# A change to a kernel

A Trainium2 kernel in raw Bass. Each change is traced through the code before it is run; then its result is given, and at the end why.

## The inputs

From the reference program:

~~~python
D_MODEL = 1024
BATCH = 1
SEQ = 256
DEPTH = 2
HEAD_DIM = 64
N_A_LAYERS = DEPTH // 2
N_B_LAYERS = DEPTH - N_A_LAYERS
DIFF_HEADS = D_MODEL // (2 * HEAD_DIM)
DIL_GROUPS = ((128, 1), (512, 4), (2048, 16))
N_GROUPS = len(DIL_GROUPS)
DIL_HEADS = D_MODEL // HEAD_DIM
D_FF = 4 * D_MODEL
ROPE_THETA = 10000.0
BLOCK = 128
LAM_STD = 0.1
EPS = 1e-6
MEM_LEN = 256
CONV_WIDTH = 256
CONV_K = 3
RET_HEADS = 4
RET_QK_DIM = 64
RET_V_DIM = 128
RET_CHUNK = 128
RET_QK = RET_HEADS * RET_QK_DIM
RET_V = RET_HEADS * RET_V_DIM
ROPE_BASE = 10000.0
SG_GROUPS = 4
SG_GROUP_DIM = 64
SG_WIDTH = SG_GROUPS * SG_GROUP_DIM
SG_CHUNK = 128
N_BRANCH = 3
XA_HEADS = 4
XA_HEAD_DIM = D_MODEL // XA_HEADS
D_FF_2 = -(-8 * D_MODEL // (3 * 256)) * 256
IN_WIDTHS = (CONV_WIDTH, CONV_WIDTH, CONV_WIDTH,
             RET_QK, RET_QK, RET_V, RET_V,
             2 * SG_WIDTH,
             N_BRANCH * D_MODEL)
IN_COLS = int(sum(IN_WIDTHS))
_drawn_inputs = setup_inputs
def setup_inputs(seed=0):
    out = dict(first_inputs(seed))
    for name, value in second_inputs(seed + 1).items():
        if name != "x":
            out[name + "_2"] = value
    return out
def setup_inputs(seed=0):
    import zlib
    import numpy as np
    out = dict(_drawn_inputs(seed))
    spreads = {}
    factors = {'a_k_gain': 3.268,
     'a_lam_q1': 8.0,
     'a_sub_gain': 2.84,
     'kv_norm': 8.0,
     'kv_k_gain': 8.0,
     'b_norm': 8.0,
     'b_q_gain': 8.0,
     'norm_mix_2': 3.604,
     'ret_gn_2': 8.0,
     'sg_ln_2': 8.0,
     'norm_xa_2': 8.0,
     'norm_mem_2': 8.0,
     'norm_ffn_2': 5.353,
     'final_norm_2': 2.854}
    for name, (base, spread) in spreads.items():
        noise = np.random.default_rng([zlib.crc32(name.encode()), seed]).standard_normal(out[name].shape)
        drawn = base * np.exp(spread * noise) if base else spread * noise
        out[name] = __import__('jax').numpy.asarray(drawn.astype(out[name].dtype))
    for name, factor in factors.items():
        out[name] = (out[name] * factor).astype(out[name].dtype)
    return out
~~~

## The kernel

This version passes the check below. Parts that the changes do not touch are left out, as marked.

~~~python
import math
from contextlib import ExitStack
import numpy as np
import concourse.bass as bass
from concourse import mybir
from concourse.alu_op_type import AluOpType as ALU
ACT = mybir.ActivationFunctionType
F32, F32R, BF16, I32 = mybir.dt.float32, mybir.dt.float32r, mybir.dt.bfloat16, mybir.dt.int32
X = mybir.AxisListType.X
P = 128
EPS = 1e-6
RAW, SPLIT = 3, 3
# ... lines 13 to 19 left out
class Marks:
# ... lines 21 to 28 left out
    def mark(self, name, key=None, by=1):
        s = self.sem(name)
        self.count[name] += by
        if key is not None:
            assert key not in self.seen, key
            self.seen[key] = (name, self.count[name])
        return s, by
    def at(self, *key):
        if self.known is None:
            self.asked.add(key)
            return self.sem("unknown"), 1
        name, value = self.known[key]
        return self.sem(name), value
# ... lines 42 to 61 left out
def build(nc, a, a_c, out, known):
    S, D = a["x"].shape[1:]
    T = S // P
# ... lines 65 to 70 left out
    with ctx:
        M = Marks(nc, ctx, known)
        mark, at = M.mark, M.at
# ... lines 74 to 104 left out
        def take(*shape):
# ... lines 106 to 112 left out
            return v.rearrange(f"p ({names}) -> p {names}", **{f"d{i}": k for i, k in enumerate(shape)})
        ps = ctx.enter_context(nc.psum_tensor("ps", [P, 8, 512], F32))
# ... lines 115 to 119 left out
        rows, grow = [], {}
        for name, n in gain_rows(L2):
            grow[name] = len(rows)
            rows.extend([name] * n)
        N1 = grow["conv0"]
        N2 = len(rows) - N1
        assert N1 <= P and N2 <= P and len(rows) <= 160
        tiles = []
        def kxn(w, k0, kc, n0, n):
            return w[k0 * P:(k0 + kc) * P, n0:n0 + n].rearrange("(c p) n -> p c n", p=P)
        def chunk_tiles(w, n0):
            for k0 in (0, 4):
                tiles.append((4, 512, [(kxn(w, k0, 4, n0, 512), 0, 512)]))
        def wide_tile(w, k0):
            tiles.append((2, 1024, [(kxn(w, k0, 2, 0, 1024), 0, 1024)]))
# ... lines 135 to 153 left out
        def halves_tiles(w):
            for k0 in (0, 4):
                for n0 in (0, 512):
                    tiles.append((4, 512, [(kxn(w, k0, 4, n0, 512), 0, 512)]))
# ... lines 158 to 163 left out
        for half in range(2):
# ... lines 165 to 174 left out
        for l in range(L2):
# ... lines 176 to 185 left out
            for j in range(NG + 1):
                if j < NG:
                    for k0 in (0, 4):
                        tiles.append((4, 512, [(kxn(a["w1_2"][l], k0, 4, j * 256, 256), 0, 256),
                                               (kxn(a["w3_2"][l], k0, 4, j * 256, 256), 256, 256)]))
# ... lines 191 to 248 left out
        f_a, f_b, f_s, f_u, *f_low = [pnf[:, 512 * j:512 * (j + 1)].rearrange("p (k s) -> p k s", k=2) for j in range(6)]
        r_wide = pnf[:, 3072:3328].rearrange("p (t c) -> p t c", t=T)
        r_row = pnf[:, 3328:3328 + S]
# ... lines 252 to 259 left out
        same = {}
# ... lines 261 to 273 left out
        def bc(ap, axis, n):
            shape = list(ap.shape)
            return ap.unsqueeze(axis).to_broadcast(shape[:axis] + [n] + shape[axis:])
        def heads(ap, d=64):
            return ap.rearrange("p (h d) -> p h d", d=d)
        def settle(eng, ins, name, *key, by=1):
            ins.then_inc(*mark(name, key, by))
            eng.wait_ge(*at(*key))
# ... lines 282 to 317 left out
        def _(sp):
            for dst_ap, src, key in ((grows[0:N1, 0, :], a["rows"][0:N1], None), (grows[0:N2, 1, :], a["rows"][N1:N1 + N2], None),
                                     (ident[:], a_c["c_ident"], ("constants",))):
                sp.dma_start(dst_ap, src).then_inc(*mark("constants_loaded", key, 16))
            for m, (kc, cols, srcs) in enumerate(tiles):
# ... lines 323 to 326 left out
                if m < 2:
                    for t in range(T):
                        last = sp.dma_start(x[:, t, m * 512:(m + 1) * 512], a["x"][0, t * P:(t + 1) * P, m * 512:(m + 1) * 512])
                        last.then_inc(*mark(f"x_loaded{m}", ("xload", m) if t == T - 1 else None, 16))
# ... lines 331 to 335 left out
                for n, (src, c0, w) in enumerate(srcs):
# ... lines 337 to 347 left out
                if m == MB + 29:
                    sp.wait_ge(*at("b av", 0, 3))
                    sp.wait_ge(*at("mem turned stored"))
# ... lines 351 to 358 left out
        def _(pe):
            c = Walk()
            def transposes(srcs):
                u = c.tu
                if u >= 2 and bank_of(u) >= TB and bank_of(u) < SC:
                    pe.wait_ge(*at("T free", u - 2))
                for j, s in enumerate(srcs):
                    n = s.shape[0]
                    ins = pe.transpose(ps[0:s.shape[1], bank_of(u), j * P:j * P + n], s, ident[0:n, 0:n])
                ins.then_inc(*mark("transposed", ("T", u)))
                c.tu += 1
            def warm(n):
                for _ in range(n):
                    pe.transpose(ps[:, OB, 0:P], ident[:], ident[:])
            def turn(src, nk, ready):
                for g in range(nk // 2):
                    for key in ready(g):
                        pe.wait_ge(*at(*key))
                    transposes([src[:, t, k * P:(k + 1) * P] for k in (2 * g, 2 * g + 1) for t in range(T)])
            def tile(h, k0, banks, start, stop, turned=None, free=None, mid=None, early=None, by_block=False, event="T free"):
                m = c.m
                kc, cols, _ = tiles[m]
                hi, lo = h
                if m not in PARTS:
                    pe.wait_ge(*at("lo", m))
                n = min(512, cols)
                halves = range(cols // n)
                for outer in range(T) if by_block else halves:
                    for inner in halves if by_block else range(T):
                        t, half = (outer, inner) if by_block else (inner, outer)
# ... lines 389 to 396 stand in the diff
                            acc = ps[:, banks[t][half], 0:n]
                            wh, wl = whi[:, m % SPLIT, w:w + n], wlo[:, m % SPLIT, w:w + n]
                            xh, xl = hi[:, k0 + k, t * P:(t + 1) * P], lo[:, k0 + k, t * P:(t + 1) * P]
                            pe.matmul(acc, xh, wh, start=start and k == 0, stop=False)
                            pe.matmul(acc, xh, wl, start=False, stop=False)
                            ins = pe.matmul(acc, xl, wh, start=False, stop=stop and k == kc - 1)
                            if k == kc - 1:
                                ins.then_inc(*mark("products", ("acc", m, t, half)))
                            if m == 0 and t == 0 and k == 0:
                                x_half(0, 1)
                            if early is not None and t == half == 0 and k == kc - 1:
                                early()
                            if mid is not None and (half, t, k) == ((0, T - 1, kc // 2 - 1) if cols == n else (1, 0, kc - 1)):
                                mid()
                c.m += 1
            def chunk(h, turned=None, k0=0, k1=KD, hooks=(None, None), early=None, late=None):
                ch = c.ch
                free = (lambda t, half: ("acc free", ch - 1, t)) if ch else None
                for mid, first in zip(hooks, (early, late)):
                    if k0 < k1:
                        kc = tiles[c.m][0]
                        tile(h, k0, ACCB, k0 == 0, k0 + kc == KD, turned, free if k0 == 0 else None, mid, first)
                        k0 += kc
                if k0 == KD:
                    c.ch += 1
            tx = {}
# ... lines 423 to 467 left out
            def a_slot(n):
# ... lines 469 to 483 left out
                if n in MEM_TURNS:
                    half = MEM_TURNS[n]
                    turned_at["mem", half] = c.tu
                    turn(memr[:, :, half * 512:half * 512 + 512], 4, lambda g: [("mem scaled",)])
# ... lines 488 to 521 left out
            def b_av(half, p):
# ... lines 523 to 530 left out
                for t in range(T):
                    for j, (g, kb) in enumerate(((0, 0), (0, 1), (1, t), (2, t))):
                        for h in range(2):
                            d = p * P + 64 * h
                            ins = pe.matmul(ps[64 * h:64 * h + 64, TB + u % 2, t * P:(t + 1) * P], b_v[g][:, kb, d:d + 64],
                                            b_pT[t][:, h, j * P:(j + 1) * P], start=j == 0, stop=j == 3)
                ins.then_inc(*mark("transposed", ("T", u)))
                same[("b av", half, p)] = ("T", u)
                turned_at["b o", half, p] = u
                c.tu += 1
            def b_hook(hook):
                half, step, p, turned = b_steps(hook)
                if p is not None:
                    b_av(half, p)
                if step is not None:
                    b_scores(half, step)
                if turned is not None:
                    b_turn_p(half, turned)
                if hook in B_TURNS:
                    b_turn(*B_TURNS[hook])
            def up_chunk(turned=None, early=None, slot=None, n=0, mid=None, h=hT[0]):
                ch = c.ch
                hi, lo = h
                for k0 in (0, 4):
                    m = c.m
                    pe.wait_ge(*at("lo", m))
                    for nb in range(4):
# ... lines 558 to 565 stand in the diff
                            xh, xl = hi[:, k0 + k, :], lo[:, k0 + k, :]
                            pe.matmul(acc, wh, xh, start=k0 == k == nb % 2 == 0, stop=False)
                            pe.matmul(acc, wh, xl, start=False, stop=False)
                            ins = pe.matmul(acc, wl, xh, start=False, stop=k0 == 4 and k == 3 and nb % 2 == 1)
                        if nb % 2:
                            ins.then_inc(*mark("products", ("acc", m, nb // 2, 0)))
                        if early is not None and k0 == 0 and nb == 1:
                            early()
                        if mid is not None and nb == 1:
                            mid(n + k0 // 4)
                    c.m += 1
                    if k0 == 4:
                        c.ch += 1
                    if slot is not None:
                        slot(n + k0 // 4)
            def up_apart(banks, turned=None, early=None, second=False):
                ch = c.ch
                hi = hT[0][0]
                for k0 in (0, 4):
                    m = c.m
                    pe.wait_ge(*at("lo", m))
                    for nb in range(4):
# ... lines 588 to 595 stand in the diff
                        for k in range(4):
                            w = k * 512 + nb * P
                            ins = pe.matmul(ps[:, banks[nb], 0:S], wlo[:, m % SPLIT, w:w + P], hi[:, k0 + k, :], start=False,
                                            stop=k0 == 4 and k == 3)
                        if nb % 2:
                            ins.then_inc(*mark("products", ("acc", m, nb // 2, 0)))
                        if early is not None and k0 == 0 and nb == 1:
                            early()
                    c.m += 1
                c.ch += 1
            def mlp(v):
                G = FF // 512
                up_apart(UP_FIRST, tx[v], lambda: x_half(v, 1))
                for j in range(1, G + 1):
                    if j < G:
                        up_apart(UP_LATER, second=j == 1)
                    for i in range(2):
                        last = j == G and i == 1
                        pe.wait_ge(*at("up lo", v, j - 1, i))
                        tile(hT[1], 4 * ((j - 1) % 2) + 2 * i, DN, j == 1 and i == 0, last, None, None,
                             (lambda: x_half(v + 1, 0)) if last else None)
            pe.wait_ge(*at("constants"))
            transposes([grows[0:N1, 0, :]])
            transposes([grows[0:N2, 1, :]])
            warm(7)
            pe.wait_ge(*at("gains"))
            x_half(0, 0)
# ... lines 623 to 652 left out
            for n in range(B_PRODUCTS):
# ... lines 654 to 660 left out
                tile(hT[0] if kind == "q" else hT[1], 4 * (n % 2), ACCB, n % 2 == 0, n % 2 == 1,
                     tx[2] if n < 4 else None, free, None, in_tile, event="b in" if n < 2 else "T free")
# ... lines 663 to 697 left out
            for l in range(L2):
# ... lines 699 to 740 left out
                for gi in range(6):
# ... lines 742 to 751 left out
                    if gi == 3:
                        pe.wait_ge(*at("wsT", l))
                        for t in range(T):
# ... lines 755 to 759 left out
                            ins.then_inc(*mark("gated", ("sg", l, t)))
# ... lines 761 to 849 left out
                ins.then_inc(*mark("row_turned", ("r turned", l)))
                for j in range(1, NG + 1):
                    if j < NG:
                        up_apart(UP_LATER, second=j == 1)
                    pe.wait_ge(*at("ff lo", l, j - 1))
# ... lines 855 to 859 left out
        def _(act):
            c = Walk()
            sc = nc.scalar
            CP = ACT.Copy
            def split(m):
                if m >= NT:
                    return
                act.wait_ge(*at("landed", m))
                if m >= SPLIT:
                    act.wait_ge(*at("acc", m - SPLIT, T - 1, tiles[m - SPLIT][1] // 1024))
                sc.activation(whi[:, m % SPLIT, :], raw[:, m % RAW, :], CP).then_inc(*mark("hi_ready", ("hi", m)))
            def split_part(m, j):
                act.wait_ge(*at(*part_landed(m, j)))
                cols = part_of(m, j)
                sc.activation(whi[:, m, cols], raw[:, m, cols], CP).then_inc(*mark("hi_ready", part("hi", m, j)))
            def tick():
                split(c.m + AHEAD)
                c.m += 1
            def hi_of(dst, gain=None, n=512, by_place=False):
                u = c.tu
                act.wait_ge(*at("T", u))
                b = ps[:, bank_of(u), 0:n].rearrange("p (k s) -> p k s", s=S)
                if gain is None:
                    ins = sc.activation(dst, b, CP)
                else:
                    for j in range(2):
                        d, s = dst[:, j, :], b[:, j, :]
                        if by_place:
                            d, s = by_position(d), by_token(s)
                        ins = sc.activation(d, s, CP, scale=gain(j))
                ins.then_inc(*mark("hi_turned", ("T hi", u)))
                c.tu += 1
            def turn(nk, dst, gain=None, first=0, by_place=False):
                for g in range(nk // 2):
                    d = dst[0][:, first + 2 * g:first + 2 * g + 2, :]
                    hi_of(d, None if gain is None else (lambda j: gain(2 * g + j)), 512, by_place)
            def x_half(v, n):
                if v in XGAIN:
                    turn(4, hT[0], lambda k: gcol(XGAIN[v], 4 * n + k), 4 * n, v == 2)
            def kv_hi(n):
                for k in range(4 * n, 4 * n + 4):
                    u = turned_at["b x"] + k // 2
                    act.wait_ge(*at("b in", u))
                    ins = sc.activation(by_position(hT[1][0][:, k, :]), by_token(ps[:, bank_of(u), k % 2 * S:(k % 2 + 1) * S]), CP,
                                        scale=gcol("kv", k))
                    if k % 2:
                        ins.then_inc(*mark("hi_turned", ("kv hi", u)))
            def plain(dst, n=512):
                u = c.tu
                act.wait_ge(*at("T", u))
                b = ps[:, TB + u % 2, 0:n]
                if len(dst.shape) == 3:
                    b = b.rearrange("p (k s) -> p k s", k=dst.shape[1])
                sc.activation(dst, b, CP).then_inc(*mark("turned_a", ("T free", u)))
                c.tu += 1
            def skip(n=1):
                c.tu += n
            def stats(v, junk):
                for t in range(T):
# ... lines 919 to 930 left out
            def out_of_acc(fn, dst, rs=None, n=512, ts=range(T)):
                ch, m = c.ch, c.m - 1
                if rs is not None:
                    act.wait_ge(*at(*rs[1]))
                for t in ts:
                    act.wait_ge(*at("acc", m, t, 0))
                    scale = 1.0 if rs is None else rs[0][:, t:t + 1]
# ... lines 938 to 960 left out
            def b_out(half, p):
# ... lines 962 to 964 left out
                if half:
                    sc.activation(by_token(hT[1][0][:, 4 + p, :]), src, CP).then_inc(*mark("hi_turned", ("T hi", u)))
                else:
                    sc.activation(by_token(b_o[:, p, :]), src, CP).then_inc(*mark("turned_a", ("T free", u)))
            def b_hook(hook):
                half, step, p, turned = b_steps(hook)
                if p is not None:
                    b_out(half, p)
                if turned is not None:
                    c.tu = turned_at["b p", half, turned]
                    for h in range(1 if half else 2):
                        plain(b_pT[turned % 2][:, h, :])
                if step is not None:
# ... lines 978 to 992 left out
            def b_products(n):
                if n < B_PRODUCTS:
                    half, kind, g = b_chunk(n)
                    if kind == "v":
# ... lines 997 to 999 left out
                        for tt in range(T):
                            same[("b v", half, g, tt)] = ("acc free", c.ch - 1, tt)
# ... lines 1002 to 1009 left out
                elif n < B_PRODUCTS + 4:
# ... lines 1011 to 1016 left out
                    same[("mem keys", 1, k)] = ("acc free", c.ch, 1)
                    c.ch += 1
                else:
# ... lines 1020 to 1023 left out
                    same[("mem values", 1, k)] = ("acc free", c.ch - 1, 1)
# ... lines 1025 to 1032 left out
            def mlp(v, l):
                G = FF // 512
# ... lines 1035 to 1095 left out
            def a_products(n):
                if n < A_UNITS:
                    i, s = n // 6, n % 6 // 2
                    if s == 2:
                        out_of_acc(CP, lambda tt: vbuf[i][:, tt, :], rs_of(0))
                        for tt in range(T):
                            same[("v", i, tt)] = ("acc free", c.ch - 1, tt)
# ... lines 1103 to 1116 left out
                elif n < A_UNITS + 4:
# ... lines 1118 to 1122 left out
                    same[("mem keys", 0, k // 4)] = ("acc free", c.ch, 1)
                    c.ch += 1
                else:
                    k = (n - A_UNITS - 4) // 2
                    if k == 0:
                        act.wait_ge(*at("mem turned stored"))
                    out_of_acc(CP, lambda tt: vms[:, tt, 512 * k:512 * k + 512])
                    same[("mem values", 0, k)] = ("acc free", c.ch - 1, 1)
# ... lines 1131 to 1143 left out
            for n in range(A_OUT):
# ... lines 1145 to 1171 left out
                if n == 5:
# ... lines 1173 to 1176 left out
                    ins.then_inc(*mark("mem_scaled_a", ("mem scaled",)))
# ... lines 1178 to 1205 left out
            for l in range(L2):
                v = VMIX[l]
                rs = rs_of(v)
                for ci in range(5):
# ... lines 1210 to 1215 left out
                    for t in range(T):
                        same[("mix out", l, ci, t)] = ("acc free", c.ch - 1, t)
                    if ci == 2:
                        same[("zT", l)] = ("T free", c.tu + 1)
# ... lines 1220 to 1305 left out
                xexps(1)
                tick()
                xp_hi(0)
                xq_hi(2)
                xo_hi(0)
                xp_hi(1)
                xq_hi(3)
                c.ch += 2
                xo_hi(1)
                tick()
                xexps(2)
                xexps(3)
                xp_hi(2)
                xp_hi(3)
                tick()
                xo_hi(2)
                xo_hi(3)
                tick()
                tick()
                c.ch += 1
                c.tu = turned_at["xa end", l] - 2
                x_half(v + 2, 0)
                for j in range(NG + 1):
                    if j < NG:
                        if j:
                            tick()
                        else:
# ... lines 1333 to 1349 stand in the diff
                        c.ch += 1
                    if j:
                        tick()
                x_half(v + 3, 0)
            v = VMIX[L2 - 1] + 3
            for t in range(T):
                for n in range(2):
                    act.wait_ge(*at("x", v, t, n))
                    if t or n:
                        act.wait_ge(*(at("sumsq half", t, 0) if n else at("sumsq half", t - 1, 1)))
                    sc.activation(junk2[:, 0:512], x[:, t, n * 512:(n + 1) * 512], ACT.Square, scale=D ** -0.5,
                                  accum_out=st[:, 2 * t + n:2 * t + n + 1]).then_inc(*mark("sumsq", ("sumsq half", t, n)))
            act.wait_ge(*at("root", 0))
            for n in range(2):
                act.wait_ge(*at("gained", 0, n))
                part_ = fin[:, 0, n * 512:(n + 1) * 512]
                sc.activation(part_, part_, CP, scale=rsp[:, 0:1]).then_inc(*mark("final_ready_a", ("final", 0, n)))
            act.wait_ge(*at("root", 1))
            act.wait_ge(*at("gained", 1, 1))
            sc.activation(fin[:, 1, 512:1024], fin[:, 1, 512:1024], CP, scale=rsp[:, 1:2]).then_inc(
                *mark("final_ready_a", ("final", 1, 1)))
            assert c.m == NT
        @block.vector
        def _(dve):
            c = Walk()
            vec = nc.vector
            def split(m):
                if m >= NT:
                    return
                dve.wait_ge(*at("landed", m))
                dve.wait_ge(*at("hi", m))
                vec.tensor_tensor(wlo[:, m % SPLIT, :], raw[:, m % RAW, :], whi[:, m % SPLIT, :], ALU.subtract).then_inc(
                    *mark("lo_ready", ("lo", m)))
            def split_part(m, j):
                dve.wait_ge(*at(*part_landed(m, j)))
                dve.wait_ge(*at(*part("hi", m, j)))
                cols = part_of(m, j)
                vec.tensor_tensor(wlo[:, m, cols], raw[:, m, cols], whi[:, m, cols], ALU.subtract).then_inc(
                    *mark("lo_ready", part("lo", m, j)))
            def tick():
                split(c.m + AHEAD)
# ... lines 1391 to 1407 stand in the diff
                    hi, lo = [b[:, first + 2 * g:first + 2 * g + 2, :] for b in h]
                    lo_of(hi, lo, None if gain is None else (lambda j: gain(2 * g + j)), 512, by_place)
            def x_half(v, n):
                if v in XGAIN:
                    turn(4, hT[0], lambda k: gcol(XGAIN[v], 4 * n + k), 4 * n, v == 2)
            def kv_lo(n):
                for k in range(4 * n, 4 * n + 4):
                    u = turned_at["b x"] + k // 2
                    dve.wait_ge(*at("kv hi", u))
# ... lines 1417 to 1424 stand in the diff
                q_, i_, y_, t_ = [nw[:, j, 0:n] for j in range(4)]
                settle(dve, vec.tensor_scalar(q_, src, inv, EPS, ALU.mult, ALU.add), "rsqrt_steps", "rsq", key, 0)
                settle(dve, vec.tensor_scalar(i_.bitcast(I32), q_.bitcast(I32), 1, None, ALU.logical_shift_right),
                       "rsqrt_steps", "rsq", key, 1)
                settle(dve, vec.tensor_scalar(y_.bitcast(I32), i_.bitcast(I32), -1.0, float(RSQRT_SEED), ALU.mult, ALU.add),
                       "rsqrt_steps", "rsq", key, 2)
                for k in range(3):
                    settle(dve, vec.scalar_tensor_tensor(t_, y_, -0.5, y_, ALU.mult, ALU.mult), "rsqrt_steps", "rsq", key, 3 + 3 * k)
                    settle(dve, vec.tensor_tensor(i_, t_, q_, ALU.mult), "rsqrt_steps", "rsq", key, 4 + 3 * k)
                    ins = vec.scalar_tensor_tensor(dst_ if k == 2 else y_, i_, 1.5, y_, ALU.add, ALU.mult)
                    if k < 2:
                        settle(dve, ins, "rsqrt_steps", "rsq", key, 5 + 3 * k)
                ins.then_inc(*mark("rsqrt_done", key))
            def row_rms(v):
                for t in range(T):
                    dve.wait_ge(*at("sumsq", v, t))
                o = 2 * (v % 2)
                rsqrt(rst[:, o:o + T], st[:, 0:T], T, 1.0 / D, "rs", v)
            def begin(v):
                x_half(v, 1)
                tick()
                row_rms(v)
            def heads_rms(i, s):
                for t in range(T):
                    dve.wait_ge(*at("sq", i, s, t))
                if i or s:
# ... lines 1451 to 1454 left out
            def rotate_heads(i, s):
# ... lines 1456 to 1460 left out
                cos, sin = bc(tabs[:, 0, ti], 2, 8), bc(tabs[:, 1, ti], 2, 8)
# ... lines 1462 to 1465 left out
            def rotate_sums(i, s):
# ... lines 1467 to 1469 left out
                vec.tensor_tensor(v, v, bc(rqk[:, s], 3, 64), ALU.mult).then_inc(*mark("heads_rotated", ("rope", i, s)))
# ... lines 1471 to 1506 left out
            def scale_o(i):
                dve.wait_ge(*at("ro", i))
                for t in range(T):
                    o = heads(nat[:, t, 512 * i:512 * i + 512], P)
                    src = heads(ps[:, OB + t, :], P) if i else o
                    vec.tensor_tensor(o, src, bc(st[:, 48 + 4 * t:52 + 4 * t], 2, P), ALU.mult).then_inc(
# ... lines 1513 to 1530 left out
            def b_hook(hook, between=None):
                half, step, p, turned = b_steps(hook)
                if p is not None and half:
                    u = turned_at["b o", half, p]
                    dve.wait_ge(*at("T hi", u))
                    vec.tensor_tensor(by_token(hT[1][1][:, 4 + p, :]), by_position(ps[:, TB + u % 2, 0:S]),
                                      by_token(hT[1][0][:, 4 + p, :]), ALU.subtract).then_inc(*mark("lo_turned", ("T free", u)))
                if step is not None:
                    b_maxes(half, step)
                if between is not None:
                    between()
                if turned is not None and half:
                    u = turned_at["b p", half, turned] + 1
                    dve.wait_ge(*at("T", u))
                    vec.tensor_copy(b_pT[turned % 2][:, 1, :], ps[:, TB + u % 2, :]).then_inc(*mark("turned_v", ("T free", u)))
                if step is not None:
# ... lines 1547 to 1556 left out
            def add_chunk(v, n, m):
                for t in range(T):
# ... lines 1559 to 1561 left out
                    same[("acc free", c.ch, t)] = ("x", v, t, n)
# ... lines 1563 to 1571 left out
            def down_to_x(v, scale=None):
                def add_half(n):
                    for t in range(T):
                        dve.wait_ge(*at("acc", last, t, n))
                        xx = x[:, t, n * 512:(n + 1) * 512]
                        if scale is None:
# ... lines 1578 to 1581 left out
                last = c.m
# ... lines 1583 to 1586 left out
            def mlp(v, l):
                G = FF // 512
# ... lines 1589 to 1623 left out
            def rope_tables(first, last):
                cos_sin = csp if first else cs
                for ti in range(first, last):
                    g = gbc[:, ti]
                    vec.tensor_tensor(tabs[:, 0, ti], cos_sin[:, 0], bc(g, 1, T), ALU.mult)
                    vec.tensor_tensor(tabs[:, 1, ti, :, 0:32], cos_sin[:, 1, :, 0:32], bc(g[:, 32:64], 1, T), ALU.mult)
                    ins = vec.tensor_tensor(tabs[:, 1, ti, :, 32:64], cos_sin[:, 1, :, 32:64], bc(g[:, 0:32], 1, T), ALU.mult)
# ... lines 1631 to 1747 left out
            for l in range(L2):
# ... lines 1749 to 1785 left out
                for gi in range(6):
# ... lines 1787 to 1812 left out
                    if gi == 0:
# ... lines 1814 to 1816 left out
                        vec.tensor_tensor(wsT, ps[:, TB + u % 2, :].rearrange("p (g c) -> p g c", g=4), bc(tril, 1, 4), ALU.mult).then_inc(
                            *mark("spatial_ready", ("T free", u)))
                        same[("wsT", l)] = ("T free", u)
# ... lines 1820 to 1822 left out
                    if gi == 2:
                        for t in range(T):
# ... lines 1825 to 1829 left out
                            vec.tensor_tensor(o, o, bc(mean, 2, P), ALU.subtract).then_inc(*mark("gn_steps", ("ret centred", l, t)))
                    if gi == 3:
                        for t in range(T):
                            dve.wait_ge(*at("ret sq", l, t))
                        settle(dve, vec.tensor_reduce(st[:, 32:40].rearrange("p (t h) -> p t h", t=T),
                                                      rop.rearrange("p t (h d) -> p t h d", d=P), X, ALU.add), "gn_steps", "gn2", l)
                        rsqrt(st[:, 40:48], st[:, 32:40], 8, 1.0 / P, "rs gn", l)
                        dve.wait_ge(*at("rs gn", l))
                        for t in range(T):
                            o = heads(on[:, t, :], P)
                            settle(dve, vec.tensor_tensor(o, o, bc(st[:, 40 + 4 * t:44 + 4 * t], 2, P), ALU.mult), "gn_steps", "gn3", l, t)
                            vec.tensor_tensor(on[:, t, :], on[:, t, :], pn[:, t, 1792:2304], ALU.mult).then_inc(
                                *mark("ret_ready", ("on", l, t)))
                        for t in range(T):
                            dve.wait_ge(*at("sg", l, t))
                            for g in range(4):
                                uu = pn[:, t, 2304 + 64 * g:2368 + 64 * g]
                                cb = grow[f"sgb{l}"] + g
                                ins = vec.scalar_tensor_tensor(uu, ps[:, SC + t, 64 * g:64 * g + 64], gT[:, cb:cb + 1], uu, ALU.add, ALU.mult)
                            ins.then_inc(*mark("spatial_gated", ("sgn", l, t)))
                def gated(b, gate, m, n, ts=range(T)):
                    for t in ts:
                        dve.wait_ge(*at("acc", m, t, n))
                        gg = gates[:, t, gate * D + 512 * n:gate * D + 512 * n + 512]
                        d = nat[:, t, 512 * n:512 * n + 512] if b == 0 else gg
                        vec.tensor_tensor(d, ps[:, DN[t][n], :], gg, ALU.mult).then_inc(
                            *mark("gated_branch", ("y", l, b, t, n)))
                def merge(b, gate, n, ts=range(T)):
                    for t in ts:
                        dve.wait_ge(*at("y", l, b, t, n))
                        gg = gates[:, t, gate * D + 512 * n:gate * D + 512 * n + 512]
# ... lines 1861 to 1869 stand in the diff
                tick()
                for n in range(2):
                    merge(1, 2, n)
                dve.wait_ge(*at("merge1", l, T - 1, 1))
                last = c.m
# ... lines 1875 to 1884 stand in the diff
                    dve.wait_ge(*at(hi_key, l))
                    vec.tensor_tensor(lo, loaded, hi, ALU.subtract).then_inc(*mark("memory_lo", (key, l)))
                tick()
                tick()
                add_chunk(v + 1, 0, c.m - 1)
                memory_lo(kmT, k_lo, k_hi, "keys hi", "keys split")
                tick()
                memory_lo(vm, v_lo, v_hi, "values hi", "values split")
                last_to_x(v + 1)
                def xq_lo(h):
                    dve.wait_ge(*at("q hi", l, h))
                    hi, lo = [b[:, 2 * h:2 * h + 2, :].rearrange("p k s -> p (k s)") for b in (q_hi, q_lo)]
                    vec.tensor_tensor(lo, ps[:, ACC + h % 2, :], hi, ALU.subtract).then_inc(*mark("q_split", ("q split", l, h)))
                    same[("acc free", c.ch, h % 2)] = ("q split", l, h)
                    c.ch += h % 2
                def xp_lo(h):
                    c.tu = turned_at["xp", l, h]
                    if h >= 2:
                        dve.wait_ge(*at("xav", l, h - 2))
                    lo_of(pT_hi[h % 2], pT_lo[h % 2])
                def xmax(h):
                    dve.wait_ge(*at("xscores", l, h))
                    dve.wait_ge(*at("xroot", l))
                    big = st[:, 60 + 2 * (h % 2):62 + 2 * (h % 2)]
                    settle(dve, vec.tensor_reduce(big, ps[:, SC + h % 2, :].rearrange("p (t c) -> p t c", t=T), X, ALU.max),
                           "maxes", "xmax", l, h)
# ... lines 1911 to 1940 left out
                xmax(2)
                xmax(3)
                xshare(2)
                xshare(3)
                tick()
                xp_lo(2)
                xp_lo(3)
                tick()
                xo_lo(2)
                xo_lo(3)
                tick()
                add_chunk(v + 2, 0, turned_at["xa tile", l] - 1)
                tick()
                c.tu = turned_at["xa end", l] - 2
                x_half(v + 2, 0)
                for t in range(T):
                    dve.wait_ge(*at("acc", turned_at["xa tile", l], t, 0))
                    xx = x[:, t, 512:1024]
                    vec.tensor_tensor(xx, ps[:, SC + t, :], xx, ALU.add).then_inc(*mark("residual", ("x", v + 2, t, 1)))
                o = 2 * ((v + 2) % 2)
                for j in range(NG + 1):
                    if j < NG:
                        if j:
                            tick()
                        else:
                            begin(v + 2)
# ... lines 1967 to 1982 stand in the diff
                        vec.tensor_tensor(lo, f_u, hi, ALU.subtract).then_inc(*mark("ff_lo", ("ff lo", l, j)))
                        c.ch += 1
                    if 0 < j < NG:
                        tick()
                if l < L2 - 1:
                    down_to_x(v + 3)
            v = VMIX[L2 - 1] + 3
            dve.wait_ge(*at("gfin"))
            for t in range(T):
                for n in range(2):
                    cols = slice(n * 512, (n + 1) * 512)
                    dve.wait_ge(*at("acc", c.m, t, n))
                    settle(dve, vec.tensor_tensor(x[:, t, cols], ps[:, DN[t][n], :], x[:, t, cols], ALU.add), "residual", "x", v, t, n)
                    vec.tensor_tensor(fin[:, t, cols], x[:, t, cols], gfin[:, cols], ALU.mult).then_inc(*mark("gained", ("gained", t, n)))
            c.m += 1
            dve.wait_ge(*at("root", 1))
            dve.wait_ge(*at("gained", 1, 0))
            vec.tensor_scalar(fin[:, 1, 0:512], fin[:, 1, 0:512], rsp[:, 1:2], None, ALU.mult).then_inc(
                *mark("final_ready_v", ("final", 1, 0)))
            assert c.m == NT
        @block.gpsimd
        def _(pool):
            g_ = nc.gpsimd
            def rotate(src, d_a, d_b, cos, sin, name, key):
                g_.tensor_tensor(d_a, src, cos, ALU.mult)
                g_.tensor_tensor(d_b[:, :, 0:32], src[:, :, 32:64], sin[:, :, 0:32], ALU.mult)
# ... lines 2009 to 2027 left out
            for i in range(NA):
                for s in range(2):
# ... lines 2030 to 2036 left out
                    if i == 1 and s == 0:
                        for half in range(2):
                            pool.wait_ge(*at("mem kept", turned_at["mem", half] + 1))
                        pool.dma_start(mem_turned, mem_t.rearrange("p k s -> p (k s)")).then_inc(
                            *mark("mem_turned_stored", ("mem turned stored",), 16))
# ... lines 2042 to 2053 left out
            for hook in range(2 * B_OUT):
                half, step, _p, _t = b_steps(hook)
                if step is not None:
# ... lines 2057 to 2073 left out
            for l in range(L2):
# ... lines 2075 to 2081 left out
                for t in range(T):
# ... lines 2083 to 2085 left out
                    rotate(heads(pn[:, t, 768:1280]), heads(rop[:, 0, :]), heads(rop[:, 1, :]), bc(cs[:, 0, t], 1, 8),
                           bc(cs[:, 1, t], 1, 8), "rotated", ("ret rope", l, t))
# ... lines 2088 to 2104 left out
        M.seen.update({key: M.seen[event] for key, event in same.items()})
# ... lines 2106 to 2108 left out
    T = S // P
# ... lines 2110 to 2136 left out
def kernel(**inputs):
    import concourse.bacc as bacc
    from concourse.bass_utils import run_bass_kernel_spmd
    S, G3 = inputs["x"].shape[1], inputs["kv_k_gain"].shape[0]
# ... lines 2141 to 2146 left out
    def program(known):
# ... lines 2148 to 2150 left out
        a = {k: ap[f"in_{k}"] for k in [*inputs, "rows", "heads"] if f"in_{k}" in ap}
# ... lines 2152 to 2158 left out
~~~

## The check

Each version is built for the chip and then run in the instruction-level simulator with its race detector on. The run must end, and the outputs must be finite and agree with the reference within bounds. A version can fail by a data race, a semaphore race, a deadlock, NaN or inf, wrong values, a read of memory that it has not written, or a refusal by the build. The simulator fills memory that was never written with NaN and refuses most reads of bytes that still belong to an earlier tile. The race detector takes semaphore waits and drains, with what follows from them, as order. Queue order serves between TensorE's matmuls and transposes, except in the row-tile case below; on another engine it does not order a compute instruction's write after an earlier compute instruction's read, whatever the distance. It also counts as data races, when nothing orders them, two engines on one PSUM bank and 32-partition quadrant, reads included; two matmuls from different row tiles of one tiling mode into one bank and quadrant; and two Pool instructions in which different Q7 cores both read or both write the same 16 partitions, the cores being counted from each operand's start partition. A wait on an engine's compute instruction covers its earlier compute instructions. Most reads of SBUF or PSUM bytes last written under another tensor's name are refused, padding included.

## Change 1, to the kernel above

~~~diff
--- before.py
+++ after.py
@@ -389,8 +389,8 @@
                         if free is not None:
                             pe.wait_ge(*at(*free(t, half)))
                         for k in range(kc):
-                            if turned is not None and t == half == 0 and k % 2 == 0:
-                                pe.wait_ge(*at(event, turned + (k0 + k) // 2))
+                            if turned is not None and t == half == 0:
+                                pe.wait_ge(*at(event if k % 2 else event + " 0", turned + (k0 + k) // 2))
                             if m in PARTS and t == 0 and k % (kc // PARTS[m]) == 0:
                                 pe.wait_ge(*at(*part("lo", m, k * PARTS[m] // kc)))
                             w = k * cols + half * n
@@ -558,8 +558,8 @@
                         if k0 == 0 and nb % 2 == 0:
                             pe.wait_ge(*at("acc free", ch - 1, nb // 2))
                         for k in range(4):
-                            if turned is not None and nb == 0 and k % 2 == 0:
-                                pe.wait_ge(*at("T free", turned + (k0 + k) // 2))
+                            if turned is not None and nb == 0:
+                                pe.wait_ge(*at("T free" if k % 2 else "T free 0", turned + (k0 + k) // 2))
                             w = k * 512 + nb * P
                             acc = ps[:, ACC + nb // 2, (nb % 2) * S:(nb % 2 + 1) * S]
                             wh, wl = whi[:, m % SPLIT, w:w + P], wlo[:, m % SPLIT, w:w + P]
@@ -588,8 +588,8 @@
                         if k0 == 0 and (nb % 2 == 0 or early is not None and nb < 2) and not (second and nb == 0):
                             pe.wait_ge(*at("acc free", ch - 1, nb if early is not None and nb < 2 else nb // 2))
                         for k in range(4):
-                            if turned is not None and nb == 0 and k % 2 == 0:
-                                pe.wait_ge(*at("T free", turned + (k0 + k) // 2))
+                            if turned is not None and nb == 0:
+                                pe.wait_ge(*at("T free" if k % 2 else "T free 0", turned + (k0 + k) // 2))
                             w = k * 512 + nb * P
                             pe.matmul(ps[:, banks[nb], :], whi[:, m % SPLIT, w:w + P], h_both[:, k0 + k, :, :], start=k0 == k == 0,
                                       stop=False)
@@ -1333,17 +1333,21 @@
                             begin(v + 2, junk2)
                         tick()
                         m = c.m - 1
-                        for b in range(2):
+                        def ff_low(b):
                             act.wait_ge(*at("acc", m, b, 0))
                             if j:
                                 act.wait_ge(*at("acc free", c.ch - 1, b))
                             first = (UP_LATER if j else UP_FIRST)[2 * b]
                             sc.activation(f_low[b], ps[:, first:first + 2, S:2 * S], CP).then_inc(*mark("low_products", ("ff low", l, j, b)))
+                        ff_low(0)
                         if j == 0:
+                            ff_low(1)
                             act.wait_ge(*at("r turned", l))
                             sc.activation(r_row, ps[:, SC, 0:S], CP).then_inc(*mark("row_scales_turned", ("r row", l)))
                         act.wait_ge(*at("ff scaled", l, j))
                         sc.activation(f_s, f_a, ACT.Sigmoid).then_inc(*mark("sigmoids", ("fsig", l, j)))
+                        if j:
+                            ff_low(1)
                         act.wait_ge(*at("ff", l, j))
                         k = 2 * (j % 2)
                         sc.activation(hT[1][0][:, k:k + 2, :], f_u, CP).then_inc(*mark("ff_hi", ("ff hi", l, j)))
@@ -1391,17 +1395,21 @@
                 c.m += 1
             def lo_of(hi, lo, gain=None, n=512, by_place=False):
                 u = c.tu
+                done = "b in" if by_place else "T free"
                 dve.wait_ge(*at("T hi", u))
                 b = ps[:, bank_of(u), 0:n].rearrange("p (k s) -> p k s", s=S)
                 if gain is None:
                     ins = vec.tensor_tensor(lo, b, hi, ALU.subtract)
+                    same[(done + " 0", u)] = (done, u)
                 else:
                     for j in range(2):
                         l_, b_, h_ = lo[:, j, :], b[:, j, :], hi[:, j, :]
                         if by_place:
                             l_, b_, h_ = by_position(l_), by_token(b_), by_position(h_)
                         ins = vec.scalar_tensor_tensor(l_, b_, gain(j), h_, ALU.mult, ALU.subtract)
-                ins.then_inc(*mark("lo_turned", ("b in" if by_place else "T free", u)))
+                        if j == 0:
+                            ins.then_inc(*mark("lo_turned", (done + " 0", u)))
+                ins.then_inc(*mark("lo_turned", (done, u)))
                 c.tu += 1
             def turn(nk, h, gain=None, first=0, by_place=False):
                 for g in range(nk // 2):
@@ -1417,8 +1425,7 @@
                     hi, lo = [by_position(h[:, k, :]) for h in hT[1]]
                     ins = vec.scalar_tensor_tensor(lo, by_token(ps[:, bank_of(u), k % 2 * S:(k % 2 + 1) * S]), gcol("kv", k), hi,
                                                    ALU.mult, ALU.subtract)
-                    if k % 2:
-                        ins.then_inc(*mark("lo_turned", ("T free", u)))
+                    ins.then_inc(*mark("lo_turned", ("T free" if k % 2 else "T free 0", u)))
             def skip(n=1):
                 c.tu += n
             def rsqrt(dst_, src, n, inv, *key):
@@ -1861,9 +1868,10 @@
                         d = nat[:, t, 512 * n:512 * n + 512]
                         vec.tensor_tensor(d, d, gg, ALU.add).then_inc(
                             *mark("merging", ("merged" if b == 2 else "merge1", l, t, n)))
-                tick()
-                for n in range(2):
-                    gated(0, 0, c.m - 1, n)
+                gated(0, 0, c.m, 0, [0])
+                tick()
+                gated(0, 0, c.m - 1, 0, [1])
+                gated(0, 0, c.m - 1, 1)
                 tick()
                 for n in range(2):
                     gated(1, 2, c.m - 1, n)
@@ -1875,10 +1883,11 @@
                 for t in range(T):
                     gated(2, 1, last, 0, [t])
                     merge(2, 1, 0, [t])
+                gated(2, 1, last, 1, [0])
+                merge(2, 1, 1, [0])
                 turn(4, hT[1])
-                for t in range(T):
-                    gated(2, 1, last, 1, [t])
-                    merge(2, 1, 1, [t])
+                gated(2, 1, last, 1, [1])
+                merge(2, 1, 1, [1])
                 tick()
                 turn(4, hT[1], None, 4)
                 def memory_lo(loaded, lo, hi, hi_key, key):
@@ -1967,16 +1976,20 @@
                             dve.wait_ge(*at("rs", v + 2))
                             vec.tensor_copy(r_wide, bc(rst[:, o:o + T], 2, P)).then_inc(*mark("row_scales_wide", ("r wide", l)))
                         tick()
-                        for b, f in enumerate((f_a, f_b)):
+                        def ff_sum(b, f):
                             first = (UP_LATER if j else UP_FIRST)[2 * b]
                             dve.wait_ge(*at("ff low", l, j, b))
                             settle(dve, vec.tensor_tensor(f, ps[:, first:first + 2, 0:S], f_low[b], ALU.add), "ff_sums", "acc free", c.ch, b)
+                        ff_sum(0, f_a)
                         if j == 0:
+                            ff_sum(1, f_b)
                             dve.wait_ge(*at("r row", l))
-                        for b, f in enumerate((f_a, f_b)):
-                            settle(dve, vec.tensor_tensor(f, f, bc(r_row, 1, 2), ALU.mult), "ff_scaled", "ff gain" if b else "ff scaled", l, j)
+                        settle(dve, vec.tensor_tensor(f_a, f_a, bc(r_row, 1, 2), ALU.mult), "ff_scaled", "ff scaled", l, j)
                         dve.wait_ge(*at("fsig", l, j))
                         settle(dve, vec.tensor_tensor(f_s, f_s, f_a, ALU.mult), "ff_steps", "ff1", l, j)
+                        settle(dve, vec.tensor_tensor(f_s, f_s, bc(r_row, 1, 2), ALU.mult), "ff_steps", "ff rows", l, j)
+                        if j:
+                            ff_sum(1, f_b)
                         settle(dve, vec.tensor_tensor(f_u, f_s, f_b, ALU.mult), "ff_ready", "ff", l, j)
                         dve.wait_ge(*at("ff hi", l, j))
                         hi, lo = [h[:, 2 * (j % 2):2 * (j % 2) + 2, :] for h in hT[1]]
~~~

### Trace

1. The diff, hunk by hunk.
- `tile`: at `t == half == 0`, every k waits. Even k takes `event + " 0"`, odd k takes `event`. It touches hT and its semaphore.
- `up_chunk` and `up_apart`: the same with "T free 0" and "T free" while `nb == 0`.
- ACT feed-forward: for j > 0, `ff_low(1)` moves after the sigmoid. It touches f_low[1], f_s and the UP_LATER banks.
- `lo_of`: with a gain, j == 0 increments lo_turned under the new key. Without a gain, `same` aliases it.
- `kv_lo`: every k increments, not only odd k.
- Branch 0: `gated(0, 0, c.m, 0, [0])` comes before `tick()`.
- Branch 2: gated and merge of (t 0, n 1) come before `turn(4, hT[1])`.
- DVE feed-forward: the second sum is delayed for j > 0, "ff gain" is dropped, and f_s is multiplied by r_row.

2. Does the value seen by k = 0 exist when only "T free 0" has arrived? For k = 0 PE reads `hi[:, k0 + k, ...]` and the same lo column. `lo_of` waits ("T hi", u), which ACT marks after both its j = 0 and j = 1 writes. The DVE j = 0 instruction then writes `lo[:, 0, :]` and increments. At k = 1 PE waits the full key, and k = 2 and 3 use u + 1. For k0 = 4, u is turned + 2 and turned + 3. Later t, half and nb come after these waits on PE. For kc = 2, k = 0 and 1 share one u. Closed by `ins.then_inc(*mark("lo_turned", (done + " 0", u)))`.

3. Does each key exist? The ungained form stores `same[(done + " 0", u)] = (done, u)`. The final update looks the event up in M.seen, and (done, u) is a real mark, so there is no chained alias. In PE's loop over `B_PRODUCTS`, n = 0 and 1 wait "b in 0" and "b in", from `lo_of` with by_place and a gain. n = 2 and 3 wait "T free 0" and "T free" from `kv_lo`, with k = 0, 2, 4, 6 giving the first and 1, 3, 5, 7 the second. Keys are unique because the names differ. In the feed-forward `mlp`, the down tile call passes turned as None, so it asks for nothing. `b_hook` and `plain` mark only "T free". Their readers wait "T free" directly and do not pass `turned`, so they ask for no "T free 0". The body of `xo_lo` and the remaining chunk calls are left out.

4. Can the extra increments upset a count? `mark` adds to the name's count in DVE trace order, and lo_turned is printed only on DVE. Values rise monotonically. An example block gives c+1 for "T free 0" and c+2 for "T free". The key ("T free", u) still sits on the last instruction that reads the PSUM bank, so `transposes` waiting ("T free", u - 2) is still safe. No semaphore race appears. At m == 0 the hook `x_half(0, 1)` now comes between the wait for k = 0 and the wait for k = 1. The DVE half 0 needs only the first transposes, so no cycle forms.

5. Branch 0, before the tick. Index: c.m before the tick equals c.m - 1 after it, so the tile is the same. Could DVE wait for a product whose weights it has yet to split? `split(c.m + AHEAD)` at this tick concerns tile c.m + AHEAD. The low half of tile c.m came from an earlier tick for any AHEAD of at least 1, and the merged branch already waits `last = c.m` in that manner. The value of AHEAD is left out. ACT's split waits the product of m - SPLIT, not a gated result of DVE. The gated_branch marks keep the order (t,n) = (0,0), (1,0), (0,1), (1,1).

6. Did the moved tick also carry a needed wait? It waits ("hi", ...) from ACT, which also covers earlier ACT writes to `gates`. The moved operation reads gate 0, columns 0 to 511, of t 0. If the gate chunks follow gi, this is the first of the six. DVE later passes `at("ret sq", l, t)` at gi == 3, and the ticks of that loop wait ACT hi marks. These would cover an ACT write at gi 0, but the gate lines are left out. The destination is `nat[:, 0, 0:512]`. The PE product waited for precedes the write, and that product itself waited for the turned conv operand if it came through `lo_of`. PSUM bank DN[0][0] is read after ("acc", m, 0, 0), while PE goes on to another bank.

7. Branch 2 before the turn. Does PE put the transposes ahead of ("acc", last, 0, 1)? In a wide tile the products are marked in the block with half 1, t 0 at `k == kc - 1`. The mid hook at `(1, 0, kc - 1)` is called after that mark, in the same iteration. Thus even if the transposes are that hook, the product DVE now waits for is already issued. PE then needs ("merged", l, t, 0) for both t, which DVE finished in the preceding loop. An early hook after half 0, t 0 would need t 1's merge before its product, so it cannot be the placement in a passing kernel. The moved merge writes `nat[:, 0, 512:1024]`, disjoint from the columns transposed first. Merging marks keep their order.

8. Feed-forward, j = 0. ACT runs low 0, low 1, row copy, sigmoid. DVE runs sum 0, sum 1, waits "r row", then scales f_a. r_row is written before its first read. The transition to UP_LATER at j = 1, where `second` skips the first free wait, sees the same early sums as before.

9. Trip j = 1. ACT: `ff_low(0)`, then waits "ff scaled". DVE: sum 0 needs only ("ff low", l, 1, 0), scales f_a and increments. ACT runs the sigmoid, then `ff_low(1)`. DVE waits "fsig", forms f_s, scales it, then waits ("ff low", l, 1, 1). Is there a cycle? ACT's second low read needs ("acc", m, 1, 0) and the previous trip's "acc free", neither later than this point. PE at j = 2 needs ("acc free", ch, 1), which comes before "ff lo" on DVE. No cycle. At j = NG - 1 the second sum still precedes the last "ff lo", and PE's final tile waits for it.

10. Races in that trip. f_low[1] is overwritten after `act.wait_ge(*at("acc free", c.ch - 1, b))`, which follows its previous read. c.ch rises only after the ff_hi write. f_a is read by the sigmoid before DVE's next sum, through "fsig". f_s is settled after each step. f_b has DVE users only, and the settled f_u multiply covers its last read. f_u is read by the lo subtract, and the next f_u write follows several settled DVE waits, which cover it. In PSUM, ACT reads columns S:2S of the pair b, and DVE reads the same banks only after "ff low". PE works in the other pair or waits for its free key. The Trainium skill's PSUM page counts a collision per bank and quadrant, and no pair of engines meets there.

11. Arithmetic. Before: sigmoid(a·r)·(a·r)·(b·r). Now: sigmoid(a·r)·(a·r)·r·b. The factors are the same, only the rounding differs. Operands are fp32 SBUF views `[P, 2, S]` with `bc(r_row, 1, 2)`, a form already used by the f_a multiply. No printed line waits for "ff gain".

12. No fault follows from the printed lines. The riskiest new access is the early gated read and `nat` write. It is held by `dve.wait_ge(*at("acc", m, t, n))` and the earlier ACT waits. A smaller risk is a turned reader whose "T free 0" key comes from a left-out writer. The forecast is a pass.

Verdict before the run: it passes the check (chance of passing: 81 in 100).

### Result

The version passed the check. It also gave the right result on a Trainium2 chip.

## Why change 1 passed

A near version failed with a data race:

~~~text
PsumBankConflict: PSUM bank conflict (core 0): DVE READ(ps) and the earlier Activation READ(ps) both use PSUM bank 2, partitions 0-31, and nothing orders them: the earlier instruction is Activation instruction #3 and engine DVE is only synchronized with Activation instructions through #2.
Prior Instruction I-10988 : ACT Activation out=[dt.float32r@h_both_set+512:[[4096, 128], [1, 256]]] in=[dt.float32@ps_set+1280:[[4096, 128], [1, 256]], 0, dt.float32@gT_set+1:[[160, 128], [1, 1]], 0] func=ActivationFunctionType.Copy  update:S[hi_turned]++1
[cut]
~~~

From that version to this one:

~~~diff
--- before.py
+++ after.py
@@ -888,6 +888,4 @@
                             d, s = by_position(d), by_token(s)
                         ins = sc.activation(d, s, CP, scale=gain(j))
-                        if j == 0:
-                            ins.then_inc(*mark("hi_turned", ("T hi 0", u)))
                 ins.then_inc(*mark("hi_turned", ("T hi", u)))
                 c.tu += 1
@@ -1399,5 +1397,5 @@
                 u = c.tu
                 done = "b in" if by_place else "T free"
-                dve.wait_ge(*at("T hi" if gain is None else "T hi 0", u))
+                dve.wait_ge(*at("T hi", u))
                 b = ps[:, bank_of(u), 0:n].rearrange("p (k s) -> p k s", s=S)
                 if gain is None:
@@ -1406,6 +1404,4 @@
                 else:
                     for j in range(2):
-                        if j:
-                            dve.wait_ge(*at("T hi", u))
                         l_, b_, h_ = lo[:, j, :], b[:, j, :], hi[:, j, :]
                         if by_place:
~~~

The easiest place to break is `lo_of`. ACT's `hi_of` and DVE's `lo_of` read the same PSUM bank, `bank_of(u)`, with a gain once per half j. The change releases PE after DVE's first half but keeps `dve.wait_ge(*at("T hi", u))` in front of both DVE reads. With a gain, ACT marks that key only after its j = 1 instruction, so DVE starts once `hi_of` has finished with the bank.

The near version marked ("T hi 0", u) after ACT's j = 0 and let DVE start there; its full wait came only at DVE's j = 1. The message's ACT read starts at `ps_set+1280` = 2·512 + 256, the second half of bank 2, with gain column `gT_set+1`. It is instruction #3, while DVE was synchronized only through #2. The DVE operands are cut, but its read was likely the j = 0 one, in the first half of that bank.

The deciding rule comes from the check's statement and the message: two engines on one PSUM bank and 32-partition quadrant need order, reads included. The Trainium skill's PSUM page agrees, even for disjoint columns. The early PE wait is different: PE reads hi and lo in SBUF, and in the banks from TB up to SC `transposes` still waits ("T free", u - 2) before it reuses a bank, marked after DVE's last read for gained turns of that key.

The trace in hindsight. The forecast was right. Step 2 decided it: it found that `lo_of` waits ("T hi", u), "which ACT marks after both its j = 0 and j = 1 writes". It used this only for the data. It never said that the same wait keeps ACT and DVE apart in the bank, and step 10 applied the bank rule only to the feed-forward. Step 12 ranked the early gated read as riskiest, whereas the near run shows the `lo_of` wait to be a real edge. Steps 3, 5 and 6 rested partly on left-out lines: the `xo_lo` body, AHEAD and the gate writes. The pass settles those doubts for the simulator run, and the chip run gave the right result as well.

To carry over. When a per-tile event is split into halves so that a consumer can start early, check for each new wait whether the engine still working on the other half uses the same PSUM bank and quadrant. Disjoint columns and read-only access do not remove that conflict.
